# A change to a kernel

A Trainium2 kernel in raw Bass. Each change is traced through the code before it is run; then its result is given, and at the end why.

## The inputs

From the reference program:

~~~python
D_MODEL = 1024
BATCH = 1
SEQ = 256
DEPTH = 2
HEAD_DIM = 64
NA_HEADS = 8
GQA_Q_HEADS = 8
GQA_KV_HEADS = 2
GRID_W = 64
NA_WIN_ROWS = 8
NA_WIN_COLS = 16
SWA_WINDOW = 128
SWA_BLOCK = 128
ROPE_THETA = 10000.0
PEER_HEADS = 8
PEER_N_KEYS = 128
PEER_N_EXPERTS = PEER_N_KEYS * PEER_N_KEYS
PEER_TOPK = 16
PEER_KEY_DIM = 256
PEER_CHUNK = 128
N_BRANCH = 2
EPS = 1e-6
NA_WIDTH = NA_HEADS * HEAD_DIM
GQA_Q_WIDTH = GQA_Q_HEADS * HEAD_DIM
GQA_KV_WIDTH = GQA_KV_HEADS * HEAD_DIM
IN_SPLITS = (NA_WIDTH, 2 * NA_WIDTH, 3 * NA_WIDTH,
             3 * NA_WIDTH + GQA_Q_WIDTH,
             3 * NA_WIDTH + GQA_Q_WIDTH + GQA_KV_WIDTH,
             3 * NA_WIDTH + GQA_Q_WIDTH + 2 * GQA_KV_WIDTH)
IN_COLS = IN_SPLITS[-1] + N_BRANCH * D_MODEL
CTX_LEN = 256
D_MIX = D_MODEL
W_ATTN = D_MIX // 4
W_FOURIER = D_MIX // 4
W_CONV = D_MIX // 4
W_POOL = D_MIX // 4
N_Q_HEADS = W_ATTN // HEAD_DIM
N_KV_HEADS = 2
Q_PER_KV = N_Q_HEADS // N_KV_HEADS
N_FOURIER_HEADS = 4
def setup_inputs(seed=0):
    out = dict(first_inputs(seed))
    for name, value in second_inputs(seed + 1).items():
        if name != "x":
            out[name + "_2"] = value
    return out
def setup_inputs(seed=0):
    import zlib
    import numpy as np
    out = dict(_drawn_inputs(seed))
    spreads = {}
    factors = {'norm_mix': 6.101,
     'gate_bias': 8.0,
     'qk_norm': 7.759,
     'na_rpb': 3.153,
     'swa_sink': 8.0,
     'norm_ffn': 5.435,
     'g_norm1_2': 5.109,
     'g_norm2_2': 10.591,
     'q_norm_g_2': 8.0,
     'k_norm_g_2': 8.0,
     'conv_dw_b_2': 55.588,
     'conv_ln_g_2': 64.0,
     'conv_ln_b_2': 64.0,
     'pool_scale_2': 7.326}
    for name, (base, spread) in spreads.items():
        noise = np.random.default_rng([zlib.crc32(name.encode()), seed]).standard_normal(out[name].shape)
        drawn = base * np.exp(spread * noise) if base else spread * noise
        out[name] = __import__('jax').numpy.asarray(drawn.astype(out[name].dtype))
    for name, factor in factors.items():
        out[name] = (out[name] * factor).astype(out[name].dtype)
    return out
~~~

## The kernel

This version passes the check below. Parts that the changes do not touch are left out, as marked.

~~~python
import math
from contextlib import ExitStack
import numpy as np
import concourse.bass as bass
from concourse import mybir
FP32 = mybir.dt.float32
U32 = mybir.dt.uint32
ALU = mybir.AluOpType
ACT = mybir.ActivationFunctionType
AX = mybir.AxisListType
P = 128
D = 1024
KD = D // P
T = 256
TT = T // P
DEPTH = 2
EPS = 1e-6
HD = 64
NA_HEADS = 8
GQA_HEADS = 8
GRID_W = 64
GRID_H = T // GRID_W
WIN_ROWS, WIN_COLS = 8, 16
# ... lines 24 to 26 left out
TOPK = 16
PEER_HEADS = 8
HALVES = 2 * PEER_HEADS
CONV = 31
CONV_PAD = CONV // 2
# ... lines 32 to 40 left out
N_FM2, N_TM2 = 9, 3
# ... lines 42 to 78 left out
SLOTS = PEER_HEADS * TOPK
PICKS = TT * SLOTS
HEADS = TT * PEER_HEADS
ROWS = 8
GROUP = 2
UP_BEHIND = 2
GROUPS = PICKS // GROUP
TILE_GROUPS = SLOTS // GROUP
Y_AT = 4
DIAGS = 8
CONTEXT_AT = (8, 4)
FFN_AT, FFO_AT = 14, 84
def beside(l, n):
    q, last = divmod(n, GROUP)
    beat = q - CONTEXT_AT[1]
    if l == 0 or last != GROUP - 1 or q % TILE_GROUPS < 2 * Y_AT:
        return False
    return FFO_AT <= beat < FFO_AT + 2 * KD or FFN_AT <= beat < FFO_AT and q % 2 == 1
def last_beside(l, t):
    return max(n for n in range(t * SLOTS, (t + 1) * SLOTS) if beside(l, n))
ON_PE = [[n for n in range(PICKS) if not beside(l, n)] for l in range(DEPTH)]
# ... lines 100 to 105 stand in the diff
        beats.setdefault(beat, []).extend([name] * n)
    if l == 0:
        put(2, "cnorm")
        for i in range(N_FM2):
# ... lines 110 to 138 left out
def item_table():
    at, table = 0, {}
    def add(name, n=1):
# ... lines 142 to 144 left out
    def attention(name, units, beside=None):
        for u in range(min(2, units)):
            add(name + "S")
        for u in range(units):
            add(name + "T")
            if u + 2 < units:
                add(name + "S")
            if beside:
                add(beside)
            add(name + "O")
    for l in range(DEPTH):
# ... lines 156 to 161 left out
        for name in QUERY_ORDER:
            add(f"{name}{l}")
        context = context_items(l)
        for q in range(CONTEXT_AT[l], GROUPS):
            if q == TILE_GROUPS + Y_AT // GROUP:
                add(f"ytr{l}", 2)
            for name in context.get(q - CONTEXT_AT[l], ()):
# ... lines 169 to 180 stand in the diff
ITEMS = item_table()
def attention_order(units):
    steps = [("S", u) for u in range(min(2, units))]
    for u in range(units):
        steps.append(("T", u))
        if u + 2 < units:
# ... lines 187 to 190 left out
def program(nc, stream, consts1, consts2, x_in, ctx_in, na_bias, experts, out):
    ctx = ExitStack()
    with ctx:
# ... lines 194 to 203 left out
        small = sb("small", [P, 4 * 512])
# ... lines 205 to 208 left out
        arena = sb("arena", [P, ARENA])
# ... lines 210 to 217 left out
        def carve(*shape):
            n = math.prod(shape)
            view = arena[:, used[0]:used[0] + n]
            used[0] += n
            assert used[0] <= ARENA, used[0]
            if len(shape) == 2:
                return view.rearrange("p (a b) -> p a b", b=shape[1])
            if len(shape) == 3:
                return view.rearrange("p (a b c) -> p a b c", b=shape[1], c=shape[2])
            return view
# ... lines 228 to 235 left out
        gates = carve(N_GATE, T)
# ... lines 237 to 248 left out
        up = carve(ROWS, D)
# ... lines 250 to 264 left out
        expert_f = carve(TOPK)
        expert = carve(PICKS).bitcast(U32)
        expd = carve(PICKS)
        ssum = carve(HEADS)
        gate = carve(PICKS)
        dot = carve(PICKS)
        gel = carve(PICKS)
# ... lines 272 to 278 stand in the diff
            view = view[:, at:at + math.prod(shape)]
            return view.rearrange("p (a b) -> p a b", b=shape[1]) if len(shape) == 2 else view
        mod_flat = mod_row[:, :, :].rearrange("p a b -> p (a b)")
        c2_c = arena[:, lent_at:lent_at + C2_CONTEXT]
        c2_v = arena[:, spare_at:spare_at + C2_VECTORS]
        h_c = lend(lent, 0, KD, T)
# ... lines 285 to 313 left out
        h2 = carve(KD, T)
# ... lines 315 to 317 left out
        rnorm2 = carve(T)
        silu_a = carve(2, T)
        glu = carve(2, T + 2 * CONV_PAD)
        raw2 = carve(2, T)
        key2 = carve(2 * T)
        sq2 = carve(3, T)
        rs2 = carve(3, T)
        rtmp2 = carve(2 * T)
        v2 = carve(2 * TT, P)
        p2 = carve(TT, 2 * P)
        f2 = carve(2, T)
        ca = carve(2, T)
        cv = carve(2, T)
        prob2 = carve(3, 2 * T)
        assert used[0] <= lent_at
        c2 = arena[:, lent_at:lent_at + C2_N]
        used[0] = lent_at + C2_N
        prob2_t = carve(2, 2 * T)
# ... lines 336 to 342 stand in the diff
            at, n = C1[f"{name}{l}"]
            return c1[:, at:at + n] if at < C1_FIXED else lent[:, at - C1_FIXED:at - C1_FIXED + n]
        def k2(name, l="", view=c2):
            at, n = C2[f"{name}{l}"]
            return view[:, at:at + n]
        sems = {}
        def sem(name):
            if name not in sems:
                sems[name] = ctx.enter_context(nc.semaphore(name))
            return sems[name]
        block_full = [sem(f"block_full{s}") for s in range(RING)]
        block_free = [sem(f"block_free{s}") for s in range(RING)]
        down_full = [sem(f"down_full{s}") for s in range(ROWS)]
        up_full = [sem(f"up_full{s}") for s in range(ROWS)]
        rows_free = [sem(f"rows_free{s}") for s in range(ROWS)]
        bank_full = sem("bank_full")
        bank_free = [sem(f"bank_free{b}") for b in range(4)]
        def copied(eng, name, j):
            m = ITEMS[name][j]
            eng.wait_ge(bank_free[m % 4], m // 4 + 1)
        class Steps:
            def __init__(self, eng, name):
                self.eng, self.own, self.n = eng, f"{name}_step", {}
            def step(self, ins, name=None, last=True):
                name = name or self.own
                self.n[name] = self.n.get(name, 0) + 1
                ins.then_inc(sem(name), 1)
                if last:
                    self.eng.wait_ge(sem(name), self.n[name])
            def need(self, name, n):
                self.eng.wait_ge(sem(name), n)
            def full(self, name, j=0):
                m = ITEMS[name][j]
                self.eng.wait_ge(bank_full, m + 1)
                return work[m % 4]
            def free(self, ins, name, j=0):
                m = ITEMS[name][j]
                ins.then_inc(bank_free[m % 4], 1)
                self.eng.wait_ge(bank_free[m % 4], m // 4 + 1)
        block = ctx.enter_context(nc.Block())
        def units1(l):
            out_ = []
            for h in range(NA_HEADS + GQA_HEADS):
# ... lines 386 to 391 left out
                out_.append(dict(q=[q[:, 0:P], q[:, P:T]], k=k, nk=T,
                                 v=[v1[:, t, v0:v0 + HD] for t in range(TT)],
                                 bias=bias1[:, h, :] if na else k1("swa_mask"),
# ... lines 395 to 397 left out
        def units2():
            out_ = []
            for s in range(4):
                base = HD * (s % 2)
                r = slice(base, base + HD)
                for t in range(TT):
                    c = slice(t * P, (t + 1) * P)
                    out_.append(dict(q=[raw2[r, s // 2, c]], k=key2[r, :], nk=2 * T,
                                     v=[v2[:, kt, base:base + HD] for kt in range(2 * TT)],
                                     bias=None, sink=None, o=mix[r, s // 2, c], base=base))
            return out_
# ... lines 409 to 413 left out
        def _(sp):
# ... lines 415 to 428 left out
        def _(pool):
# ... lines 430 to 433 left out
            for l in range(DEPTH):
# ... lines 435 to 438 left out
                def fetch_up(n):
                    m = l * PICKS + n
                    if m >= ROWS:
                        pool.wait_ge(rows_free[m % ROWS], m // ROWS)
                    pool.indirect_dma_start(up[:, m % ROWS, :], None, experts[2 * l + 1],
                                            bass.IndirectOffsetOnAxis(ap=expert[:, n:n + 1], axis=0))\
                        .then_inc(up_full[m % ROWS], 16)
                for n in range(PICKS):
                    if n % TOPK == 0:
                        pool.wait_ge(sem(f"picked{l}"), n // TOPK + 1)
                    if n == TOPK + ROWS // 2:
                        pool.wait_ge(bank_full, ITEMS[f"score{l}"][PEER_HEADS - 1] + 1)
# ... lines 451 to 456 left out
                    if n == PICKS - ROWS:
                        pool.wait_ge(bank_full, ITEMS["cout" if l == 0 else "cffo"][KD - 1] + 1)
# ... lines 459 to 462 left out
                    if n >= ROWS:
                        pool.wait_ge(sem(f"dotted{l}"), (n - ROWS) // GROUP + 1)
                    pool.indirect_dma_start(down[:, (l * PICKS + n) % ROWS, :], None, experts[2 * l],
                                            bass.IndirectOffsetOnAxis(ap=expert[:, n:n + 1], axis=0))\
                        .then_inc(down_full[(l * PICKS + n) % ROWS], 16)
# ... lines 468 to 472 left out
            pool.memset(glu[:, :, :], 0.0).then_inc(sem("glu_zero"), 1)
        @block.tensor
        def _(pe):
            at = [0]
            owed = []
            def mm(o, w, r, start=True, stop=True, inc=None, **kw):
                ins = nc.tensor.matmul(o, w, r, start=start, stop=stop, **kw)
                if inc is not None:
                    ins.then_inc(inc, 1)
                elif owed:
                    ins.then_inc(owed.pop(0), 1)
                return ins
# ... lines 485 to 505 left out
            def bank(name, j=0):
                m = ITEMS[name][j]
                if m >= 4:
                    pe.wait_ge(bank_free[m % 4], m // 4)
                return work[m % 4]
            def group(o, n_k, rhs, last, first=None):
                for k in range(n_k):
                    w = tile()
                    if first:
                        pe.wait_ge(sem(first[0]), first[1] * (k + 1))
                    read_inc = last and k == n_k - 1
                    mm(o, w, rhs(k), k == 0, k == n_k - 1, inc=bank_full if read_inc else None)
                    read()
# ... lines 519 to 536 left out
            def transpose_to(o, src, ident, inc=None):
                ins = nc.tensor.transpose(o, src, ident)
                if inc is not None:
                    ins.then_inc(inc, 1)
            def attention(name, units, prob_, prob_t_, ready, beside=None, more=None):
                pe.wait_ge(sem(ready[0]), ready[1])
                copied(pe, *ready[2:])
                for kind, u in attention_order(len(units)):
                    if kind == "G":
                        if beside:
                            group(bank(beside, u)[:, 0:T], KD, lambda k: h1[:, k, :], True)
                            if u in MOD_UNITS:
                                more(1)
                        continue
                    un = units[u]
                    b = bank(f"{name}{kind}", u)
                    nq, nk = len(un["q"]), un["nk"]
                    if kind == "S":
                        for g in range(nq):
                            mm(b[:, g * nk:(g + 1) * nk], un["q"][g], un["k"],
                               inc=bank_full if g == nq - 1 else None)
                    elif kind == "T":
                        pe.wait_ge(sem(f"{name}_prob"), u + 1)
                        for g in range(nq):
                            for kt in range(nk // P):
                                transpose_to(b[:, (kt * nq + g) * P:(kt * nq + g + 1) * P],
                                             prob_[:, u % 3, g * nk + kt * P:g * nk + (kt + 1) * P],
                                             k1("ident"),
                                             bank_full if (g == nq - 1 and kt == nk // P - 1) else None)
                    else:
                        copied(pe, f"{name}T", u)
                        base = un["base"]
                        for kt in range(nk // P):
                            mm(b[base:base + HD, 0:nq * P], un["v"][kt],
                               prob_t_[:, u % 2, kt * nq * P:(kt + 1) * nq * P],
                               kt == 0, kt == nk // P - 1, inc=bank_full if kt == nk // P - 1 else None)
            pe.wait_ge(sem("c1_loaded"), 16)
            for l in range(DEPTH):
# ... lines 575 to 618 left out
                for j in range(3):
# ... lines 620 to 622 left out
                    src = qk1[:, 8 + 2 * j:10 + 2 * j, :].rearrange("p a b -> p (a b)")
# ... lines 624 to 658 left out
                def rows_of_tile(t):
# ... lines 660 to 663 left out
                    for k in range(KD):
                        transpose_to(tok[:, k * P:(k + 1) * P], h1[:, k, t * P:(t + 1) * P], k1("ident"),
                                     sem(f"tok{l}") if k == KD - 1 else None)
                def slot(n):
# ... lines 668 to 674 stand in the diff
                           j == 0, l == 0 and j == SLOTS - 1, inc=rows_free[s] if a else None)
                early = 0
                query(0)
# ... lines 678 to 689 left out
                def add_side(t):
                    m = l * PICKS + last_beside(l, t)
                    pe.wait_ge(rows_free[m % ROWS], m // ROWS + 1)
# ... lines 693 to 838 left out
                for t in range(TT):
# ... lines 840 to 850 left out
                    if t:
                        for _ in context:
# ... lines 853 to 855 left out
                add_up(TT - 1)
                align()
# ... lines 858 to 865 stand in the diff
                    b = bank(f"tm{l}", t)
                    for k in range(KD):
# ... lines 868 to 877 stand in the diff
                    for a in range(2 - j):
                        mm(b[:, a * T:(a + 1) * T], k2("rot2"), key2[:, T:2 * T] if j else raw2[:, a, :],
# ... lines 880 to 892 stand in the diff
                    for t in range(TT):
                        for part in range(2):
                            c = (2 * t + part) * T
                            mm(b[:, a * T:(a + 1) * T],
                               ab[:, t, (2 * a + part) * P:(2 * a + part + 1) * P], dn[:, c:c + T],
                               t + part == 0, t + part == 2,
                               inc=bank_full if a + t + part == 3 else None)
# ... lines 900 to 929 stand in the diff
                    group(b[:, 0:T], 2, lambda k: cs[:, k, :], True)
                copied(pe, f"pw{l}", 1)
                for n in range(KD):
                    b = bank(f"out2_{l}", n)
                    group(b[:, 0:T], KD, lambda k: mix[:, k, :], True)
                square_sum(f"fnorm2_{l}", f"sqf2_{l}", k1("ones_d"), lambda k: h2[:, k, :], KD, T, 1)
# ... lines 936 to 954 left out
        def _(act):
            A = Steps(act, "act")
            f = nc.scalar.activation
            def attention(name, units, prob_, prob_t_, beside=None):
                def exps(u):
                    un = units[u]
                    nq, nk, s = len(un["q"]), un["nk"], u % 3
                    A.need(f"{name}_score", u + 1)
                    if un["sink"] is not None:
                        for g in range(nq):
                            A.step(f(sink_e[:, s, g:g + 1], un["sink"], ACT.Exp, bias=neg_mx[:, s, g:g + 1]))
                    for g in range(nq):
                        c = prob_[:, s, g * nk:(g + 1) * nk]
                        A.step(f(c, c, ACT.Exp, bias=neg_mx[:, s, g:g + 1], accum_out=total[:, s, g:g + 1]),
                               f"{name}_exp")
                exps(0)
                for u, un in enumerate(units):
                    if u + 1 < len(units):
                        exps(u + 1)
                    base, nq = un["base"], len(un["q"])
                    b = A.full(f"{name}T", u)
                    A.free(f(prob_t_[:, u % 2, :], b[:, :], ACT.Copy), f"{name}T", u)
                    if beside:
                        b = A.full(beside, u)
                        A.free(f(gates[:, u, :], b[:, 0:T], ACT.Copy), beside, u)
                    b = A.full(f"{name}O", u)
                    A.free(f(un["o"], b[base:base + HD, 0:nq * P], ACT.Copy), f"{name}O", u)
# ... lines 982 to 985 left out
            for l in range(DEPTH):
# ... lines 987 to 1016 left out
                for j in range(KD // 2):
                    for n in (2 * j, 2 * j + 1, KD + 2 * j, KD + 2 * j + 1):
                        A.step(f(gates[:, n, :], gates[:, n, :], ACT.Sigmoid,
                                 bias=k1("gate_bias", l)[:, n:n + 1]), f"gated{l}")
# ... lines 1021 to 1027 left out
                def query(h):
                    b = A.full(f"query{l}", h)
                    A.free(f(flat(qp[:, 2 * h:2 * h + 2, :]), b[:, :], ACT.Copy), f"query{l}", h)
                def score(h):
                    b = A.full(f"score{l}", h)
                    A.free(f(sc[:, :, 2 * h:2 * h + 2, :].rearrange("p t a k -> p t (a k)"),
                             b[:, :].rearrange("p (t a) -> p t a", t=TT), ACT.Copy), f"score{l}", h)
                def gates_of(h):
# ... lines 1036 to 1045 stand in the diff
                    query(h)
                    score(h - 1)
                    if h in (4, 5):
# ... lines 1049 to 1055 stand in the diff
                    for k in ks:
                        A.need(scaled, k + 1)
                        A.step(f(h_c[:, k, :], h_c[:, k, :], ACT.Identity,
                                 bias=mods[:, layer, chunk * KD + k, 0:1]), done, last=False)
                def squares_c(done):
                    for j in range(KD // 2):
                        A.step(f(flat(h_c[:, 2 * j:2 * j + 2, :]), flat(xc[:, 2 * j:2 * j + 2, :]), ACT.Square),
# ... lines 1063 to 1069 left out
                def context_mixers():
                    for beat in range(94):
# ... lines 1072 to 1135 left out
                        elif beat in (82, 83):
                            g = beat - 82
                            b = A.full("cplin", g)
                            A.free(f(mix_c[:, 6 + g, :], b[:, 0:T], ACT.Identity,
                                     scale=k2("pool_scale", 0, c2_c)[:, g:g + 1]), "cplin", g)
                        elif beat == 84:
                            root_c(rnorm_f, "cvar")
                        elif beat == 88:
                            for g in range(2):
                                A.need("conv_normed_c", g + 1)
                                A.step(f(cs_c[:, g, :], cv_c[:, g, :], ACT.Silu, scale=k2("ln_g", 0, c2_c)[:, g:g + 1],
                                         bias=k2("ln_b", 0, c2_c)[:, g:g + 1]), "cs_c")
# ... lines 1148 to 1152 left out
                def context_rest():
                    for beat in range(123):
# ... lines 1155 to 1173 left out
                        elif beat == 119:
                            b = A.full("ckey")
                            A.free(f(key_raw_c, b[:, 0:T], ACT.Copy), "ckey")
                            A.step(f(key_sq_c, key_raw_c, ACT.Square), "key_sq_c")
                        elif beat == 120:
                            b = A.full("cval")
                            A.free(f(flat(val_c[:, 1, :, :]), b[:, 0:T], ACT.Copy), "cval")
                        elif beat == 122:
                            root_c(key_rs_c, "ckn")
                        yield
# ... lines 1184 to 1190 stand in the diff
                    if at_end == 0 and h + 1 < HEADS:
                        gates_of(h + 1)
                    if (q + 1) % TILE_GROUPS == 0:
                        if l:
                            A.need(f"summed{l}", (q + 1) // TILE_GROUPS)
                        else:
                            m = l * PICKS + (q + 1) * GROUP - 1
                            act.wait_ge(rows_free[m % ROWS], m // ROWS + 1)
# ... lines 1199 to 1202 left out
            for l in range(DEPTH):
# ... lines 1204 to 1212 left out
                if l == 0:
                    A.need("qk_normed_c", 4)
                A.step(f(key2[:, 0:T], key_c[:, l, :], ACT.Copy), f"keys_c{l}")
                A.step(f(flat(v2[:, 0:TT, :]), flat(val_c[:, l, :, :]), ACT.Copy), f"keys_c{l}")
                def shift(scaled, done, chunk):
                    for k in range(KD):
                        A.need(scaled, k + 1)
# ... lines 1220 to 1270 stand in the diff
                for k in range(KD):
                    copied(act, f"out2_{l}", k)
                    A.step(f(h2[:, k, :], x1[:, k, :], ACT.Square), f"sqf2_{l}", last=False)
                b = A.full(f"fnorm2_{l}")
                A.free(f(rnorm2, b[:, 0:T], ACT.Sqrt, bias=k1("eps")), f"fnorm2_{l}")
                shift(f"hsf2_{l}", f"hf2_{l}", 3)
                for j in range(KF):
# ... lines 1278 to 1280 left out
                    A.free(f(silu_a[:, j % 2, :], b[:, 0:T], ACT.Silu), f"ffn{l}", 2 * j)
        @block.vector
        def _(dve):
            V = Steps(dve, "dve")
# ... lines 1285 to 1291 stand in the diff
                    b = V.full(f"{name}S", u)
                    if un["bias"] is not None:
                        V.free(stt(prob_[:, s, :], b[:, :], SCALE, un["bias"], ALU.mult, ALU.add), f"{name}S", u)
                    else:
                        V.free(v.tensor_scalar(prob_[:, s, :], b[:, :], SCALE, None, ALU.mult), f"{name}S", u)
                    V.step(v.tensor_reduce(mx[:, s, 0:nq], prob_[:, s, :].rearrange("p (a b) -> p a b", a=nq),
# ... lines 1298 to 1304 left out
                def normalise(u):
# ... lines 1306 to 1311 left out
                    for g in range(nq):
                        c = prob_[:, s, g * nk:(g + 1) * nk]
                        ins = v.tensor_scalar(c, c, total[:, s, g:g + 1], None, ALU.mult)
                        if g == nq - 1:
                            V.step(ins, f"{name}_prob")
                score(0)
                for u in range(len(units)):
# ... lines 1319 to 1324 stand in the diff
                    copied(dve, item, 0)
                    V.step(v.reciprocal(r, r))
                    for k in range(KD):
                        V.step(stt(h1[:, k, :], x1[:, k, :], g[:, k:k + 1], r), done, last=False)
                def mod_set(r):
                    n = WIDE * WIDE
                    V.need(f"mod_turned{l}", r + 1)
# ... lines 1332 to 1383 left out
                def rank(n):
# ... lines 1385 to 1402 left out
                    four = eq[:, :, :].rearrange("p (a k) b -> p a k b", a=2)
                    V.step(v.tensor_tensor(four, four, si_f[:, :, :].unsqueeze(2).broadcast_to([P, 2, TOPK, TOPK]),
                                           ALU.mult))
                    V.step(v.tensor_reduce(key, eq[:, :, :], AX.X, ALU.add))
                    yield
                    V.step(stt(expert_f, key[:, 0:TOPK], float(KEYS), key[:, TOPK:2 * TOPK], ALU.mult, ALU.add))
                    V.step(v.tensor_copy(expert[:, c], expert_f), f"picked{l}")
                    V.step(v.tensor_scalar(expd[:, c], top, top[:, 0:1], None, ALU.subtract), f"logit{l}")
                    yield
                def gates_of(n):
# ... lines 1413 to 1419 stand in the diff
                        m = l * PICKS + n
                        V.need(f"down_full{m % ROWS}", 16 * (m // ROWS + 1))
                        row = down[:, m % ROWS, :]
                        ins = v.scalar_tensor_tensor(row, row, 1.0, tok, ALU.mult,
                                                     ALU.mult, accum_out=dot[:, n:n + 1])
                    V.step(ins, f"dotted{l}")
# ... lines 1426 to 1454 stand in the diff
                        o = x1[:, 4 * a:4 * a + 4, t * P:(t + 1) * P]
                        V.free(v.tensor_tensor(o, b[:, :].rearrange("p (a b) -> p a b", b=P), o, ALU.add),
                               f"ytr{l}", 2 * t + a)
                def scales_c(gs, g, layer, chunk, view):
                    V.step(stt(gs.unsqueeze(2), mods[:, layer, chunk * KD:(chunk + 1) * KD, 0:1], 1.0,
                               k2(g, layer, view).unsqueeze(2), ALU.add, ALU.mult))
# ... lines 1461 to 1470 left out
                def convolve_c():
                    for n in range(2):
                        w = k2("dw_w", 0, c2_c)[:, n * CONV:(n + 1) * CONV]
                        o = cv_c[:, n, :]
                        for j in range(CONV):
                            src = glu_c[:, n, j:j + T]
                            if j == 0:
                                V.step(v.tensor_scalar(o, src, w[:, 0:1], k2("dw_b", 0, c2_c)[:, n:n + 1],
                                                       ALU.mult, ALU.add))
# ... lines 1480 to 1483 left out
                def context_mixers():
                    taps = convolve_c()
# ... lines 1486 to 1562 left out
                for n in range(2):
                    for _ in rank(n):
                        pass
                for q in range(GROUPS):
                    n, part = divmod(q * GROUP, TOPK)
                    if part == 0:
# ... lines 1569 to 1584 stand in the diff
                mod = mods[:, l, :, :]
                for gs, g, chunk in ((gs1, "g1", 1), (gs2, "g2", 4)):
                    V.step(stt(gs.unsqueeze(2), mod[:, chunk * KD:(chunk + 1) * KD, 1:2], 1.0, k2(g, l).unsqueeze(2),
                               ALU.add, ALU.mult))
                def normalise_tokens(item, gs, done):
                    copied(dve, item, 0)
                    V.step(v.reciprocal(rnorm2, rnorm2))
# ... lines 1592 to 1606 stand in the diff
                    q = key2[:, T:2 * T] if j else flat(raw2[:, :, :])
                    wide = lambda ap: ap[:, 0:m * T]
# ... lines 1609 to 1626 stand in the diff
                copied(dve, f"var{l}", 0)
                V.step(v.reciprocal(rnorm2, rnorm2))
                for n in range(2):
                    V.step(v.tensor_tensor(cv[:, n, :], cv[:, n, :], rnorm2, ALU.mult), f"conv_normed{l}")
# ... lines 1631 to 1650 left out
def stream_parts(a):
# ... lines 1652 to 1659 left out
    def put_mixers(l, order):
        w = a["w_in_2"][l]
        features = [w[:, head_columns(0, ATT2_ORDER)[n * P:(n + 1) * P]] for n in range(2)]
        features += [w[:, 256:384]] + [w[:, 512 + n * P:512 + (n + 1) * P] for n in range(6)]
        for n in order:
            put(features[n])
        put(np.concatenate([w[:, 384:512], w[:, 1280:1536], np.zeros((D, (TM_WIDE - N_TM2) * P), w.dtype)], axis=1),
            "k")
        put(a["w_fourier_2"][l])
        wp = a["w_pool_2"][l]
        bd = np.zeros((2, P, P), np.float32)
        for g in range(4):
            r = slice(HD * (g % 2), HD * (g % 2) + HD)
            bd[g // 2, r, r] = wp[g]
        parts.append(bd)
        put(a["w_conv_pw_2"][l])
        put(a["w_out_2"][l][head_columns(0, ATT2_ORDER) + list(range(256, D))])
# ... lines 1677 to 1682 left out
    for l in range(DEPTH):
# ... lines 1684 to 1710 left out
        if l == 0:
            put_mixers(0, CONTEXT_FM)
        else:
            put_ffn(0)
            put(a["w_in_2"][1][:, 256:384])
# ... lines 1716 to 1722 stand in the diff
def stream_array(a):
    parts = stream_parts(a)
    out = np.zeros((N_BLOCKS, P, BT, P), np.float32)
# ... lines 1726 to 1746 left out
def first_constants(a):
# ... lines 1748 to 1767 left out
    cs = np.clip(c - WIN_COLS // 2, 0, GRID_W - WIN_COLS)
# ... lines 1769 to 1828 left out
    full = rpb[:, :, dr, dc].reshape(DEPTH, NA_HEADS, TT, P, T)
# ... lines 1830 to 1850 left out
~~~

## The check

Each version is built for the chip and then run in the instruction-level simulator with its race detector on. The run must end, and the outputs must be finite and agree with the reference within bounds. A version can fail by a data race, a semaphore race, a deadlock, NaN or inf, wrong values, a read of memory that it has not written, or a refusal by the build. The simulator fills memory that was never written with NaN and refuses most reads of bytes that still belong to an earlier tile.

## Change 1, to the kernel above

~~~diff
--- before.py
+++ after.py
@@ -100,6 +100,10 @@
 PLACE = [{n: p for p, n in enumerate(ON_PE[l])} for l in range(DEPTH)]
 CONTEXT_FM = (5, 6, 7, 8, 0, 1, 2, 3, 4)
 CONTEXT_UNITS = 8
+TOKEN_FM = (0, 1, 2, 5, 6, 7, 8, 3, 4)
+NORMS_AFTER = 5
+TAPS_FIRST = 30
+TAPS_UNIT = -(-(2 * CONV - TAPS_FIRST) // 8)
 def context_items(l):
     beats = {}
     def put(beat, name, n=1):
@@ -169,12 +173,12 @@
                 add(name)
         add(f"ytr{l}", 2)
     for l in range(DEPTH):
-        for name, n in (("norm2_", 1), ("fm", 9),
-                        ("tm", TT), ("hn2_", 3), ("rot2_", 2)):
+        for name, n in (("norm2_", 1), ("fm", NORMS_AFTER), ("hn2_", 3), ("fm", N_FM2 - NORMS_AFTER),
+                        ("tm", TT), ("rot2_", 2)):
             add(f"{name}{l}", n)
         attention(f"attx{l}", 8)
-        for name, n in (("dft", 3), ("four", 2), ("pool", 2), ("plin", 2),
-                        ("mean", 1), ("var", 1), ("pw", 2), ("out2_", 8), ("fnorm2_", 1),
+        for name, n in (("mean", 1), ("dft", 2), ("pool", 2), ("var", 1), ("dft", 1), ("four", 2), ("plin", 2),
+                        ("pw", 2), ("out2_", 8), ("fnorm2_", 1),
                         ("ffn", 2 * KF), ("ffo", 8)):
             add(f"{name}{l}", n)
     return table
@@ -272,7 +276,6 @@
         diag = carve(DIAGS, P)
         y_row = carve(D)
         rnorm_f = carve(T)
-        weight = carve(1)
         y_side = y_row
         spare_at = used[0]
         def lend(view, at, *shape):
@@ -336,7 +339,7 @@
         yf = carve(2, T)
         cs = carve(2, T)
         hid = carve(KF, T)
-        csq = lend(small, 0, 2, T)
+        csq = lend(small, 6 * T, 2, T)
         ab = lend(small, 0, TT, 2 * T)
         zp = lend(small, 4 * T, 2, T)
         def k1(name, l=""):
@@ -668,7 +671,7 @@
                     t, j = divmod(n, SLOTS)
                     s = (l * PICKS + n) % ROWS
                     at_diag = PLACE[l][n]
-                    pe.wait_ge(sem(f"weighed{l}"), at_diag + 1)
+                    pe.wait_ge(sem(f"weighed{l}"), n + 1)
                     pe.wait_ge(up_full[s], 16 * ((l * PICKS + n) // ROWS + 1))
                     for a in range(2):
                         mm(y_acc[:, a * 512:(a + 1) * 512], diag[:, at_diag % DIAGS, :], up[:, s, a * 512:(a + 1) * 512],
@@ -858,8 +861,13 @@
             pe.wait_ge(sem("c2_loaded"), 16)
             for l in range(DEPTH):
                 square_sum(f"norm2_{l}", f"sq2_{l}", k1("ones_d"), lambda k: h2[:, k, :], KD, T, 1)
-                for n in range(N_FM2):
-                    group(bank(f"fm{l}", n)[:, 0:T], KD, lambda k: h2[:, k, :], True, (f"h2_{l}", 1) if n == 0 else None)
+                for i in range(N_FM2):
+                    if i == NORMS_AFTER:
+                        for j in range(3):
+                            b = bank(f"hn2_{l}", j)
+                            pe.wait_ge(sem(f"sq_head2_{l}"), j + 1)
+                            mm(b[:, 0:T], k1("head_mean"), sq2[:, j, :], inc=bank_full)
+                    group(bank(f"fm{l}", i)[:, 0:T], KD, lambda k: h2[:, k, :], True, (f"h2_{l}", 1) if i == 0 else None)
                 ws = [tiles(TM_WIDE) for _ in range(KD)]
                 for t in range(TT):
                     n = N_TM2 * P
@@ -868,10 +876,6 @@
                         mm(b[:, 0:n], h2[:, k, t * P:(t + 1) * P], ws[k][:, 0:n], k == 0, k == KD - 1,
                            inc=bank_full if k == KD - 1 else None)
                 read(KD * TM_WIDE)
-                for j in range(3):
-                    b = bank(f"hn2_{l}", j)
-                    pe.wait_ge(sem(f"sq_head2_{l}"), j + 1)
-                    mm(b[:, 0:T], k1("head_mean"), sq2[:, j, :], inc=bank_full)
                 for j in range(2):
                     b = bank(f"rot2_{l}", j)
                     pe.wait_ge(sem(f"qk_normed2_{l}"), 2 + j)
@@ -880,13 +884,31 @@
                            inc=bank_full if a == 1 - j else None)
                 pe.wait_ge(sem(f"keys_c{l}"), 2)
                 attention(f"attx{l}", units2(), prob2, prob2_t, (f"rotated2_{l}", 2, f"tm{l}", TT - 1))
-                copied(pe, f"fm{l}", 4)
-                dn = k2("dft_n")
+                b = bank(f"mean{l}")
+                pe.wait_ge(sem(f"conv{l}"), 2)
+                for k in range(2):
+                    mm(b[:, 0:T], k2("ones_c"), cv[:, k, :], k == 0, k == 1, inc=bank_full if k else None)
+                copied(pe, f"fm{l}", N_FM2 - 1)
                 for t in range(TT):
                     b = bank(f"dft{l}", t)
                     for a in range(2):
                         mm(b[:, a * T:(a + 1) * T], f2[:, a, t * P:(t + 1) * P], k2("dft_d"),
                            inc=bank_full if a == 1 else None)
+                copied(pe, f"tm{l}", TT - 1)
+                pm = k2("pool")
+                for c in range(2):
+                    b = bank(f"pool{l}", c)
+                    for a in range(2):
+                        for t in range(TT):
+                            o = ((2 * c + a) * TT + t) * T
+                            mm(b[:, a * T:(a + 1) * T], p2[:, t, c * P:(c + 1) * P],
+                               pm[:, o:o + T], t == 0, t == TT - 1,
+                               inc=bank_full if a + t == 2 else None)
+                b = bank(f"var{l}")
+                pe.wait_ge(sem(f"csq{l}"), 2)
+                for k in range(2):
+                    mm(b[:, 0:T], k2("ones_c"), csq[:, k, :], k == 0, k == 1, inc=bank_full if k else None)
+                dn = k2("dft_n")
                 b = bank(f"dft{l}", 2)
                 copied(pe, f"dft{l}", 1)
                 for a in range(2):
@@ -900,30 +922,10 @@
                 copied(pe, f"dft{l}", 2)
                 for n in range(2):
                     group(bank(f"four{l}", n)[:, 0:T], 2, lambda k: yf[:, k, :], True)
-                copied(pe, f"tm{l}", TT - 1)
-                pm = k2("pool")
-                for c in range(2):
-                    b = bank(f"pool{l}", c)
-                    for a in range(2):
-                        for t in range(TT):
-                            o = ((2 * c + a) * TT + t) * T
-                            mm(b[:, a * T:(a + 1) * T], p2[:, t, c * P:(c + 1) * P],
-                               pm[:, o:o + T], t == 0, t == TT - 1,
-                               inc=bank_full if a + t == 2 else None)
                 for c in range(2):
                     b = bank(f"plin{l}", c)
                     copied(pe, f"pool{l}", 1)
                     group(b[:, 0:T], 1, lambda k: zp[:, c, :], True)
-                b = bank(f"mean{l}")
-                pe.wait_ge(sem(f"conv{l}"), 2)
-                for k in range(2):
-                    mm(b[:, 0:T], k2("ones_c"), cv[:, k, :], k == 0, k == 1,
-                       inc=bank_full if k else None)
-                b = bank(f"var{l}")
-                pe.wait_ge(sem(f"csq{l}"), 2)
-                for k in range(2):
-                    mm(b[:, 0:T], k2("ones_c"), csq[:, k, :], k == 0, k == 1,
-                       inc=bank_full if k else None)
                 pe.wait_ge(sem(f"cs{l}"), 2)
                 for n in range(2):
                     b = bank(f"pw{l}", n)
@@ -1036,10 +1038,23 @@
                     c = slice(h * TOPK, (h + 1) * TOPK)
                     A.need(f"logit{l}", h + 1)
                     A.step(f(expd[:, c], expd[:, c], ACT.Exp, accum_out=ssum[:, h:h + 1]), f"expd{l}")
-                def gelu(q):
+                def weigh(q):
                     A.need(f"dotted{l}", q + 1)
+                    A.need(f"gates{l}", q * GROUP // TOPK + 1)
                     c = slice(q * GROUP, (q + 1) * GROUP)
-                    A.step(f(gel[:, c], dot[:, c], ACT.Gelu), f"gelu{l}")
+                    A.step(f(gel[:, c], dot[:, c], ACT.Gelu))
+                    for n in range(q * GROUP, (q + 1) * GROUP):
+                        A.step(f(gel[:, n:n + 1], gel[:, n:n + 1], ACT.Copy, scale=gate[:, n:n + 1]),
+                               f"weighed{l}" if beside(l, n) else None)
+                    for n in range(q * GROUP, (q + 1) * GROUP):
+                        if beside(l, n):
+                            continue
+                        place = PLACE[l][n]
+                        if place >= DIAGS:
+                            m = l * PICKS + ON_PE[l][place - DIAGS]
+                            act.wait_ge(rows_free[m % ROWS], m // ROWS + 1)
+                        f(diag[:, place % DIAGS, :], k1("ident"), ACT.Copy, scale=gel[:, n:n + 1])\
+                            .then_inc(sem(f"weighed{l}"), 1)
                 early = 0
                 query(0)
                 for h in range(1, PEER_HEADS):
@@ -1049,7 +1064,7 @@
                         gates_of(h - 4)
                     if h in EARLY:
                         for q in range(early, early + EARLY_SLOTS // GROUP):
-                            gelu(q)
+                            weigh(q)
                         early += EARLY_SLOTS // GROUP
                 score(PEER_HEADS - 1)
                 def shift_c(ks, scaled, done, layer, chunk):
@@ -1184,7 +1199,7 @@
                 context = context_rest() if l else context_mixers()
                 for q in range(GROUPS):
                     if q >= early:
-                        gelu(q)
+                        weigh(q)
                     if q >= CONTEXT_AT[l]:
                         next(context, None)
                     h, at_end = divmod((q + 1) * GROUP, TOPK)
@@ -1220,51 +1235,52 @@
                         c = h2[:, k, :]
                         A.step(f(c, c, ACT.Identity, bias=mod[:, chunk * KD + k, 1:2]), done, last=False)
                 shift(f"hs2_{l}", f"h2_{l}", 0)
-                for n in range(N_FM2):
-                    b = A.full(f"fm{l}", n)
+                for i, n in enumerate(TOKEN_FM):
+                    if i == NORMS_AFTER:
+                        for j in range(3):
+                            b = A.full(f"hn2_{l}", j)
+                            A.free(f(rs2[:, j, :], b[:, 0:T], ACT.Sqrt, bias=k1("eps")), f"hn2_{l}", j)
+                    b = A.full(f"fm{l}", i)
                     if n < 3:
                         o = key2[:, T:2 * T] if n == 2 else raw2[:, n, :]
-                        A.free(f(o, b[:, 0:T], ACT.Copy), f"fm{l}", n)
+                        A.free(f(o, b[:, 0:T], ACT.Copy), f"fm{l}", i)
                         A.step(f(sq2[:, n, :], o, ACT.Square), f"sq_head2_{l}")
                     elif n < 5:
-                        A.free(f(f2[:, n - 3, :], b[:, 0:T], ACT.Copy), f"fm{l}", n)
+                        A.free(f(f2[:, n - 3, :], b[:, 0:T], ACT.Copy), f"fm{l}", i)
                     elif n < 7:
-                        A.free(f(ca[:, n - 5, :], b[:, 0:T], ACT.Copy), f"fm{l}", n)
+                        A.free(f(ca[:, n - 5, :], b[:, 0:T], ACT.Copy), f"fm{l}", i)
                     else:
-                        A.free(f(cv[:, n - 7, :], b[:, 0:T], ACT.Sigmoid), f"fm{l}", n)
+                        A.free(f(cv[:, n - 7, :], b[:, 0:T], ACT.Sigmoid), f"fm{l}", i)
                 for t in range(TT):
                     b = A.full(f"tm{l}", t)
                     f(v2[:, TT + t, :], b[:, 0:P], ACT.Copy)
                     A.free(f(p2[:, t, :], b[:, P:N_TM2 * P], ACT.Copy), f"tm{l}", t)
-                for j in range(3):
-                    b = A.full(f"hn2_{l}", j)
-                    A.free(f(rs2[:, j, :], b[:, 0:T], ACT.Sqrt, bias=k1("eps")), f"hn2_{l}", j)
                 attention(f"attx{l}", units2(), prob2, prob2_t)
                 for t in range(TT):
                     b = A.full(f"dft{l}", t)
                     A.free(f(ab[:, t, :], b[:, :], ACT.Copy), f"dft{l}", t)
+                copied(act, f"mean{l}", 0)
+                for g in range(2):
+                    A.step(f(csq[:, g, :], cv[:, g, :], ACT.Square), f"csq{l}")
+                for g in range(2):
+                    b = A.full(f"pool{l}", g)
+                    f(zp[0:HD, g, :], b[0:HD, 0:T], ACT.Copy)
+                    A.free(f(zp[HD:P, g, :], b[HD:P, T:2 * T], ACT.Copy), f"pool{l}", g)
+                b = A.full(f"var{l}")
+                A.free(f(rnorm2, b[:, 0:T], ACT.Sqrt, bias=k1("eps")), f"var{l}")
                 b = A.full(f"dft{l}", 2)
                 A.free(f(flat(yf[:, :, :]), b[:, :], ACT.Copy), f"dft{l}", 2)
+                for g in range(2):
+                    A.need(f"conv_normed{l}", g + 1)
+                    A.step(f(cs[:, g, :], cv[:, g, :], ACT.Silu, scale=k2("ln_g", l)[:, g:g + 1],
+                             bias=k2("ln_b", l)[:, g:g + 1]), f"cs{l}")
                 for n in range(2):
                     b = A.full(f"four{l}", n)
                     A.free(f(mix[:, 2 + n, :], b[:, 0:T], ACT.Copy), f"four{l}", n)
                 for g in range(2):
-                    b = A.full(f"pool{l}", g)
-                    f(zp[0:HD, g, :], b[0:HD, 0:T], ACT.Copy)
-                    A.free(f(zp[HD:P, g, :], b[HD:P, T:2 * T], ACT.Copy), f"pool{l}", g)
-                for g in range(2):
                     b = A.full(f"plin{l}", g)
                     A.free(f(mix[:, 6 + g, :], b[:, 0:T], ACT.Identity, scale=k2("pool_scale", l)[:, g:g + 1]),
                            f"plin{l}", g)
-                copied(act, f"mean{l}", 0)
-                for g in range(2):
-                    A.step(f(csq[:, g, :], cv[:, g, :], ACT.Square), f"csq{l}")
-                b = A.full(f"var{l}")
-                A.free(f(rnorm2, b[:, 0:T], ACT.Sqrt, bias=k1("eps")), f"var{l}")
-                for g in range(2):
-                    A.need(f"conv_normed{l}", g + 1)
-                    A.step(f(cs[:, g, :], cv[:, g, :], ACT.Silu, scale=k2("ln_g", l)[:, g:g + 1],
-                             bias=k2("ln_b", l)[:, g:g + 1]), f"cs{l}")
                 for g in range(2):
                     b = A.full(f"pw{l}", g)
                     A.free(f(mix[:, 4 + g, :], b[:, 0:T], ACT.Copy), f"pw{l}", g)
@@ -1285,7 +1301,7 @@
             v = nc.vector
             def stt(o, a, s, b, op0=ALU.mult, op1=ALU.mult):
                 return v.scalar_tensor_tensor(o, a, s, b, op0, op1)
-            def attention(name, units, prob_):
+            def attention(name, units, prob_, taps=None):
                 def score(u):
                     un = units[u]
                     nq, s = len(un["q"]), u % 3
@@ -1319,6 +1335,9 @@
                     if u + 1 < len(units):
                         score(u + 1)
                     normalise(u)
+                    if taps:
+                        for _ in range(TAPS_UNIT):
+                            next(taps, None)
             V.need("c1_loaded", 16)
             for l in range(DEPTH):
                 def normalise_features(item, r, g, done):
@@ -1413,7 +1432,7 @@
                     c = slice(n * TOPK, (n + 1) * TOPK)
                     V.need(f"expd{l}", n + 1)
                     V.step(v.reciprocal(ssum[:, n:n + 1], ssum[:, n:n + 1]))
-                    V.step(v.tensor_scalar(gate[:, c], expd[:, c], ssum[:, n:n + 1], None, ALU.mult))
+                    V.step(v.tensor_scalar(gate[:, c], expd[:, c], ssum[:, n:n + 1], None, ALU.mult), f"gates{l}")
                 def dots(q):
                     V.need(f"tok{l}", q // TILE_GROUPS + 1)
                     for n in range(q * GROUP, (q + 1) * GROUP):
@@ -1426,29 +1445,20 @@
                 def add_beside(n):
                     t, j = divmod(n, SLOTS)
                     m = l * PICKS + n
-                    V.step(v.tensor_tensor(weight[:, 0:1], gel[:, n:n + 1], gate[:, n:n + 1], ALU.mult))
+                    V.need(f"weighed{l}", n + 1)
                     V.need(f"up_full{m % ROWS}", 16 * (m // ROWS + 1))
                     if not any(beside(l, m) for m in range(t * SLOTS, n)):
                         if t:
                             V.full(f"ytr{l}", 2 * t - 1)
-                        ins = v.tensor_scalar(y_side, up[:, m % ROWS, :], weight[:, 0:1], None, ALU.mult)
+                        ins = v.tensor_scalar(y_side, up[:, m % ROWS, :], gel[:, n:n + 1], None, ALU.mult)
                     else:
-                        ins = stt(y_side, up[:, m % ROWS, :], weight[:, 0:1], y_side, ALU.mult, ALU.add)
+                        ins = stt(y_side, up[:, m % ROWS, :], gel[:, n:n + 1], y_side, ALU.mult, ALU.add)
                     ins.then_inc(rows_free[m % ROWS], 1)
                     V.need(f"rows_free{m % ROWS}", m // ROWS + 1)
-                def weigh(q):
-                    V.need(f"gelu{l}", q + 1)
+                def add_group(q):
                     for n in range(q * GROUP, (q + 1) * GROUP):
-                        m = l * PICKS + n
                         if beside(l, n):
                             add_beside(n)
-                            continue
-                        at_diag = PLACE[l][n]
-                        if at_diag >= DIAGS:
-                            m = l * PICKS + ON_PE[l][at_diag - DIAGS]
-                            V.need(f"rows_free{m % ROWS}", m // ROWS + 1)
-                        v.tensor_scalar(diag[:, at_diag % DIAGS, :], k1("ident"), gel[:, n:n + 1],
-                                        gate[:, n:n + 1], ALU.mult, ALU.mult).then_inc(sem(f"weighed{l}"), 1)
                 def add_up(t):
                     for a in range(2):
                         b = V.full(f"ytr{l}", 2 * t + a)
@@ -1569,16 +1579,16 @@
                         gates_of(n)
                         ranking = rank(n + 2) if n + 2 < HEADS else iter(())
                     if q % TILE_GROUPS == 0 and q:
-                        weigh(q - 1)
+                        add_group(q - 1)
                     dots(q)
                     next(ranking, None)
                     if q % TILE_GROUPS:
-                        weigh(q - 1)
+                        add_group(q - 1)
                     if q % TILE_GROUPS == Y_AT and q > Y_AT:
                         add_up(q // TILE_GROUPS - 1)
                     if q >= CONTEXT_AT[l]:
                         next(context, None)
-                weigh(GROUPS - 1)
+                add_group(GROUPS - 1)
                 add_up(TT - 1)
             V.need("c2_loaded", 16)
             for l in range(DEPTH):
@@ -1592,15 +1602,31 @@
                     for k in range(KD):
                         V.step(stt(h2[:, k, :], x1[:, k, :], gs[:, k:k + 1], rnorm2), done, last=False)
                 normalise_tokens(f"norm2_{l}", gs1, f"hs2_{l}")
-                V.need("glu_zero", 1)
-                for n in range(2):
-                    copied(dve, f"fm{l}", 7 + n)
-                    V.step(v.tensor_tensor(glu[:, n, CONV_PAD:CONV_PAD + T], ca[:, n, :], cv[:, n, :], ALU.mult))
                 for j in range(3):
                     copied(dve, f"hn2_{l}", j)
                     V.step(v.reciprocal(rs2[:, j, :], rs2[:, j, :]))
                     o = key2[:, T:2 * T] if j == 2 else raw2[:, j, :]
                     V.step(stt(o, o, k2("g_k" if j == 2 else "g_q", l), rs2[:, j, :]), f"qk_normed2_{l}")
+                V.need("glu_zero", 1)
+                for n in range(2):
+                    copied(dve, f"fm{l}", TOKEN_FM.index(7 + n))
+                    V.step(v.tensor_tensor(glu[:, n, CONV_PAD:CONV_PAD + T], ca[:, n, :], cv[:, n, :], ALU.mult))
+                def convolve():
+                    for n in range(2):
+                        w = k2("dw_w", l)[:, n * CONV:(n + 1) * CONV]
+                        o = cv[:, n, :]
+                        for j in range(CONV):
+                            src = glu[:, n, j:j + T]
+                            if j == 0:
+                                V.step(v.tensor_scalar(o, src, w[:, 0:1], k2("dw_b", l)[:, n:n + 1],
+                                                       ALU.mult, ALU.add))
+                            else:
+                                V.step(stt(o, src, w[:, j:j + 1], o, ALU.mult, ALU.add),
+                                       f"conv{l}" if j == CONV - 1 else None)
+                            yield
+                taps = convolve()
+                for _ in range(TAPS_FIRST):
+                    next(taps)
                 for j in range(2):
                     m = 2 - j
                     b = V.full(f"rot2_{l}", j)
@@ -1609,18 +1635,7 @@
                     V.free(v.tensor_tensor(wide(rtmp2), wide(b), wide(k2("sin2")), ALU.mult), f"rot2_{l}", j)
                     V.step(v.tensor_tensor(q, q, wide(k2("cos2")), ALU.mult))
                     V.step(v.tensor_tensor(q, q, wide(rtmp2), ALU.add), f"rotated2_{l}")
-                attention(f"attx{l}", units2(), prob2)
-                for n in range(2):
-                    w = k2("dw_w", l)[:, n * CONV:(n + 1) * CONV]
-                    o = cv[:, n, :]
-                    for j in range(CONV):
-                        src = glu[:, n, j:j + T]
-                        if j == 0:
-                            V.step(v.tensor_scalar(o, src, w[:, 0:1], k2("dw_b", l)[:, n:n + 1],
-                                                   ALU.mult, ALU.add))
-                        else:
-                            V.step(stt(o, src, w[:, j:j + 1], o, ALU.mult, ALU.add),
-                                   f"conv{l}" if j == CONV - 1 else None)
+                attention(f"attx{l}", units2(), prob2, taps)
                 b = V.full(f"mean{l}")
                 V.step(v.tensor_tensor(cv[:, 0, :], cv[:, 0, :], b[:, 0:T], ALU.subtract))
                 V.free(v.tensor_tensor(cv[:, 1, :], cv[:, 1, :], b[:, 0:T], ALU.subtract), f"mean{l}")
@@ -1716,7 +1731,7 @@
             put(a["w_in_2"][1][:, 384:512])
         align()
     for l in range(DEPTH):
-        put_mixers(l, range(N_FM2))
+        put_mixers(l, TOKEN_FM)
         put_ffn(l)
         align()
     return parts
~~~

### Trace

1. Diff walk.
 - Constants: `TOKEN_FM`, `NORMS_AFTER = 5`, `TAPS_FIRST = 30`, `TAPS_UNIT`.
 - `item_table`: bank items of the second mixers are reordered (fm 5, hn2, fm 4, tm, rot2; mean, dft 2, pool, var, dft 1, four, plin, pw).
 - `weight` is dropped; `csq` moves in `small` from 0 to `6 * T`.
 - PE `slot` waits `weighed{l}` at `n + 1` instead of `at_diag + 1`.
 - PE: hn2 moves between fm 4 and fm 5; mean, pool and var move forward.
 - ACT: `gelu` becomes `weigh`, which writes gel, scales it by gate, writes `diag`, and increments `weighed{l}`. The ACT order of the mixers changes.
 - DVE: attention takes `taps`; `gates_of` increments `gates{l}`; `add_beside` waits `weighed{l}` at n+1; diag writing leaves DVE; the convolution is interleaved.
 - Stream: `put_mixers(l, TOKEN_FM)`.

2. Bank order. PE issues norm2, fm 0..4, hn2 0..2, fm 5..8, tm, rot2, attx, mean, dft 0, dft 1, pool 0, pool 1, var, dft 2, four, plin, pw. The table lists the same sequence. With mean as item m, pool 1 is m+4 and waits for the mean bank, which DVE frees after its second subtraction. DVE waits there only on the mean itself. Var is m+5 and needs dft 0, which ACT frees before `copied(act, mean)`. No cycle appears.

3. TOKEN_FM. Positions 0..4 carry features 0, 1, 2, 5, 6, so all three `sq_head2` increments come before ACT waits for hn2 at i = 5, and PE's `wait_ge(sq_head2, j + 1)` can be met. Features 7 and 8 are positions 5 and 6, found by `TOKEN_FM.index(7 + n)`. Features 3 and 4 are positions 7 and 8; PE's `copied(pe, fm, N_FM2 - 1)` covers f2. The stream is packed in the same order, and hn2 consumes no streamed tile.

4. Taps. ceil((62 - 30)/8) = 4, and 30 + 8*4 = 62, so every tap runs within eight units; tap 62 executes before its yield. `conv{l}` reaches 2, which PE awaits only after its attention. Does tap 0 overwrite `cv` before glu reads it? Both glu products end in `V.step` with a wait, ahead of `convolve()`.

5. csq. `small` is 2048 wide, 8T. ab takes 0..4T, zp 4T..6T, csq 6T..8T: disjoint. ACT writes csq after `copied(act, mean)`, and the `mean` release follows both subtractions (the first by its own step). PE reads csq after `csq{l}` 2. rnorm2 is written after var and inverted by DVE after `copied(dve, var)`; this chain is unchanged.

6. gates. ACT waits `gates{l}` at `q*GROUP//TOPK + 1`. DVE runs `gates_of(n)` at part 0, before `dots(q)`, so `dotted{l}` q+1 already implies it; no new cycle arises. `gate` is complete because that step carries the named increment.

7. Diag reuse across layers. Layer 1 places 0..7 have no rows_free wait. ACT at the end of layer 0 waits `rows_free` for the last row, which is a PE release, so PE has finished reading layer 0's diags. Within a layer, place p waits for the release by `ON_PE[l][place - DIAGS]`, eight PE picks back. The early PE loop is left out, so the margin there is not settled from print.

8. Operands of `weigh`. An activation Copy with a `[128,1]` scale from SBUF is legal: the Trainium skill's ScalarE page allows scale as a per-partition pointer operand. A `[P,1]` result needs a semaphore before the next instruction uses it as scale; for an on-PE pick, the gel step uses ACT's own counter and waits. That RAW closes.

9. Counting `weighed{l}`. `beside` is False for l = 0, so layer 0 increments it once per pick in pick order, and `n + 1` is right. For l = 1, beside picks have `last == GROUP - 1`, so they are odd. The first: q = 19 gives beat 15, which lies in FFN_AT..FFO_AT, and q is odd, so n = 39 is beside and n = 38 stays on PE. Before group 19 the value is 38.

10. Group 19 on ACT. Pick 38: `A.step(f(gel...), None)` increments ACT's own semaphore. Pick 39: the step increments `weighed1`, taking the value to 39. Only then does the second loop write `diag[:, 38 % 8]` (slot 6) with `.then_inc(sem("weighed1"), 1)`, taking it to 40.
 PE's `slot(38)` waits `weighed1 >= 39`. That value is reached by the beside pick's gel copy, not by the diag write. DVE's `need(weighed, 40)` for pick 39 is met by the diag, so DVE is covered.

11. Does ACT's own wait repair this? `A.step(..., "weighed1")` counts only its own calls, so it waits `>= 1`, already true. It neither delays the increment nor orders the diag. Between 39 and 40 ACT also waits for the release of pick 30, then writes slot 6.

12. Does something else order PE's read after the diag write? `slot` also waits `up_full`, raised by Pool's gather, unrelated to ACT's diag. Bank waits on PE reach four items back, and lines 840 to 850 are left out, so an accidental order through a later ACT release cannot be excluded for some groups. The printed lines give none. Program order on PE orders PE alone; the Trainium skill says engines run in parallel and synchronize only through semaphores.

13. Extent. The shift recurs at a middle trip: q = 51 has pick 102 on PE waiting 103, again reached by pick 103's gel copy. In beats 84 to 99 every group with q % 64 at least 8 is affected. The next group's count realigns, since each group adds exactly 2, so no hang results and the wait never becomes impossible. All increments come from one strict-FIFO engine, so no rival increments meet the wait; the fault is an unordered pair on `diag`.

14. Weighing. The mixers' reorder closes by bank order and named counts. The `weighed{l}` wait in layer 1 is one increment short for the even pick of every beside group. Forecast: the race detector is expected to report ACT's write of `diag` against PE's matmul read, first around pick 38 of layer 1. A stale diag giving wrong values is the less likely form; the hidden PE waits are the remaining chance of a pass.

Verdict before the run: it fails with a data race (chance of passing: 13 in 100).

### Result

The version failed with a data race.

~~~text
RaceCondition: Single-core race (core 0)
READ(arena) without proper synchronization with prior op WRITE(arena) which is Activation instruction #1181, but this READ is only synchronized with Activation instructions through #1180.
Prior Instruction I-14422 : ACT Activation wait:S[rows_free6]>=36 out=[dt.float32@arena_set+28032:[[30960, 128], [1, 128]]] in=[dt.float32@c1_set+384:[[1241, 128], [1, 128]], 0, dt.float32@arena_set+27046:[[30960, 128], [1, 1]], 0] func=ActivationFunctionType.Copy  update:S[weighed1]++1
Current Instruction I-7991 :  PE Matmult wait:S[up_full6]>=592 out=[dt.float32@acc_set:[[2048, 128], [1, 512]]] in=[dt.float32@arena_set+14336:[[30960, 128], [1, 512]], dt.float32@arena_set+28032:[[30960, 128], [1, 128]]] start_tensor_calc=False stop_tensor_calc=False tile_size=(128, 128) tile_position=(0, 0) 
~~~

## Trying a fix

Steps 9 and 10 found this fault. The message is pick 38 of layer 1: `weighed1`, `rows_free6` at 36 for pick 30, `up_full6` at 592 = 16 * 37, gel at 27046, diag slot 6 at 28032. ACT #1180 is pick 39's gel copy, #1181 the diag write. `weigh` must count in pick order.

~~~diff
--- before.py
+++ after.py
@@ -1047,5 +1047,4 @@
                         A.step(f(gel[:, n:n + 1], gel[:, n:n + 1], ACT.Copy, scale=gate[:, n:n + 1]),
                                f"weighed{l}" if beside(l, n) else None)
-                    for n in range(q * GROUP, (q + 1) * GROUP):
                         if beside(l, n):
                             continue
~~~

With one loop, pick 38's diag write raises `weighed1` to 39 and pick 39's gel copy raises it to 40, so both waits for `n + 1` name their own producer. Each group still adds two, and 40 already needed the diag write before, so no new cycle of waits appears. Layer 0 keeps its count. The remaining risk is a second fault behind this one: the moved `csq`, the reordered banks, or the left-out waits on PE. Chance of passing: 80 in 100.

The patched version passed the check.

The pass confirms that writing each diagonal before the next pick's gel copy orders PE's read; the patched version was not run on a chip. The patch cures the fault and keeps the whole change. It gives up one freedom: the group's second gel copy now stands behind the first pick's `act.wait_ge(rows_free[m % ROWS], m // ROWS + 1)` wherever that wait applies. The printed code shows no other place to mend.

## Why change 1 failed

The deciding rule, read from the code, is that a count raised by one engine's compute instructions proves, of that engine's compute, only the increments that reached it and the compute instructions before them, so item n needs its own write no later than the first n + 1 of them. Before the change only diag writes raised `weighed{l}`, and PE waited on `at_diag + 1`. A chip is exposed too: the Trainium skill's architecture page says engines synchronize only through semaphores, so PE may read the previous diagonal in that slot (not run).

The trace in hindsight. The forecast was right, and step 10 decided it. Step 7 left the reuse margin unsettled because the early PE loop is left out, and step 12 could not exclude an accidental order because lines 840 to 850 are left out. The failing run settles step 12's doubt for pick 38: no hidden wait orders that read. The pass of the patched version, which keeps the mixers' reorder, agrees with steps 2 to 6 as far as the simulator shows. The trace named no second fault, and the last run showed none.

To carry over. When one semaphore comes to count two kinds of event and the waiter uses an item index, walk one mixed group and check that the increments fall in item order, so that value n + 1 cannot be reached before item n's own write.
